# A change to a kernel

A Trainium2 kernel in Tile. Each change is traced through the code before it is run; then its result is given, and at the end why.

## The inputs

From the reference program:

~~~python
D_MODEL = 2048
BATCH = 1
SEQ = 256
DEPTH = 2
CHUNK = 64
LEFT_CHUNKS = 8
BAND = (LEFT_CHUNKS + 1) * CHUNK
MAX_REL = 128
N_MEM = 256
MIX_WIDTH = D_MODEL
A_WIDTH = MIX_WIDTH // 2
A_HEADS = 8
A_HEAD_DIM = A_WIDTH // A_HEADS
B_WIDTH = MIX_WIDTH // 4
B_HEADS = 4
B_DV = B_WIDTH // B_HEADS
B_DK = B_DV // 2
B_KEY_WIDTH = B_HEADS * B_DK
GATE_RANK = 16
GATE_TAU = 16.0
M_WIDTH = MIX_WIDTH // 4
M_HEADS = 4
M_HEAD_DIM = M_WIDTH // M_HEADS
IN_SPLITS = (A_WIDTH, A_WIDTH, A_WIDTH, A_WIDTH,
             B_KEY_WIDTH, B_KEY_WIDTH, B_WIDTH, B_WIDTH, GATE_RANK,
             M_WIDTH, M_WIDTH)
IN_WIDTH = sum(IN_SPLITS)
VALUE_SPLITS = (2, 6)
DEEPNORM_ALPHA = (2.0 * DEPTH) ** 0.25
DEEPNORM_BETA = (8.0 * DEPTH) ** -0.25
LN_EPS = 1e-5
RMS_EPS = 1e-6
NEG_INF = -1e30
kernel_name = "hybrid_chunk_attn_gla_mem_deepnorm"
_drawn_inputs = setup_inputs
def setup_inputs(seed: int = 0) -> dict:
    key = jax.random.key(seed)
    ks = jax.random.split(key, 12)
    f32 = jnp.float32
    x = jax.random.normal(ks[0], (BATCH, SEQ, D_MODEL), f32)
    mem = jax.random.normal(ks[1], (N_MEM, D_MODEL), f32)[None].repeat(BATCH, axis=0) \
        + 0.1 * jax.random.normal(ks[2], (BATCH, N_MEM, D_MODEL), f32)
    col_scale = jnp.concatenate([
        jnp.full((n,), DEEPNORM_BETA if i in VALUE_SPLITS else 1.0, f32) for i, n in enumerate(IN_SPLITS)])
    w_in = jax.random.normal(ks[3], (DEPTH, D_MODEL, IN_WIDTH), f32) * (D_MODEL ** -0.5) * col_scale
    a_rel_bias = 0.1 * jax.random.normal(ks[4], (DEPTH, A_HEADS, 2 * MAX_REL + 1), f32)
    b_gate_w = jax.random.normal(ks[5], (DEPTH, GATE_RANK, B_KEY_WIDTH), f32) * (GATE_RANK ** -0.5)
    b_gate_b = 0.1 * jax.random.normal(ks[6], (DEPTH, B_KEY_WIDTH), f32)
    b_norm_g = 1.0 + 0.02 * jax.random.normal(ks[7], (DEPTH, B_DV), f32)
    kv_scale = jnp.concatenate([jnp.ones((M_WIDTH,), f32), jnp.full((M_WIDTH,), DEEPNORM_BETA, f32)])
    w_mem_kv = jax.random.normal(ks[8], (DEPTH, D_MODEL, 2 * M_WIDTH), f32) * (D_MODEL ** -0.5) * kv_scale
    w_out = jax.random.normal(ks[9], (DEPTH, MIX_WIDTH, D_MODEL), f32) * (MIX_WIDTH ** -0.5) * DEEPNORM_BETA
    ln_g = 1.0 + 0.02 * jax.random.normal(ks[10], (DEPTH, D_MODEL), f32)
    ln_b = 0.02 * jax.random.normal(ks[11], (DEPTH, D_MODEL), f32)
    return {"x": x, "mem": mem, "w_in": w_in, "a_rel_bias": a_rel_bias, "b_gate_w": b_gate_w,
            "b_gate_b": b_gate_b, "b_norm_g": b_norm_g, "w_mem_kv": w_mem_kv, "w_out": w_out,
            "ln_g": ln_g, "ln_b": ln_b}
def setup_inputs(seed=0):
    import zlib
    import numpy as np
    out = dict(_drawn_inputs(seed))
    spreads = {}
    factors = {'mem': 7.456,
     'a_rel_bias': 8.0,
     'b_gate_w': 3.844,
     'b_gate_b': 8.0,
     'b_norm_g': 8.0,
     'w_mem_kv': 6.515}
    for name, (base, spread) in spreads.items():
        noise = np.random.default_rng([zlib.crc32(name.encode()), seed]).standard_normal(out[name].shape)
        drawn = base * np.exp(spread * noise) if base else spread * noise
        out[name] = __import__('jax').numpy.asarray(drawn.astype(out[name].dtype))
    for name, factor in factors.items():
        out[name] = (out[name] * factor).astype(out[name].dtype)
    return out
~~~

## The kernel

This version passes the check below. Parts that the changes do not touch are left out, as marked.

~~~python
import math
from contextlib import ExitStack
import concourse.bass as bass
import concourse.tile as tile
from concourse import mybir
from concourse._compat import with_exitstack
F32 = mybir.dt.float32
F32R = mybir.dt.float32r
I32 = mybir.dt.int32
U8 = mybir.dt.uint8
AF = mybir.ActivationFunctionType
ALU = mybir.AluOpType
AX = mybir.AxisListType
P = 128
D = 2048
T = 256
L = 2
CH = 64
NEG = -1e30
ALPHA = (2.0 * L) ** 0.25
LN_EPS = 1e-5
RMS_EPS = 1e-6
SCALE = P ** -0.5
LEVELS = (32, 16, 8, 4, 2, 1)
VISITS = ((-1, 0), (1, 2), (3, 4), (5,))
PART_B = "WB" * 12
PART_A = "TW" * 16
QUARTERS = (3, 2)
OUT_B = ("BBBOBOBBKBKBOB", "BBKBKBKBKB")
OUT_A = ("TKTK" + "TO" * 10 + "OOO", "TK" * 4 + "TO" * 4 + "OOOO")
G_MK, G_MV, G_BQK, G_AQ0, G_AK0, G_AQ1, G_AK1, G_MQ, G_BZ, G_AZ0, G_AZ1, G_MZ, G_WO = range(13)
HI_AHEAD, LO_AHEAD, RAWS = 3, 2, 4
SUM_AHEAD, FIRST_SUM_AHEAD = 10, 20
ZEROS = 22
FILL = 5
AHEAD = 4000
class Load:
    def __init__(self, src, shape, home=None, quarter=None):
        self.src, self.shape, self.home, self.quarter = src, shape, home, quarter
        self.raw = self.hi = self.lo = self.room = None
        self.parts = None
        self.plus = None
        self.behind = None
# ... lines 44 to 50 left out
):
    nc = tc.nc
    pe, dve, act, pool, sp = nc.tensor, nc.vector, nc.scalar, nc.gpsimd, nc.sync
    ctx.enter_context(tc.manual_schedule(engines={mybir.EngineType.PE, mybir.EngineType.SP}))
    def enter(name, bufs=1, **kw):
        return ctx.enter_context(tc.tile_pool(name=name, bufs=bufs, **kw))
# ... lines 57 to 60 left out
    hd = enter("hd", 1)
# ... lines 62 to 64 left out
    ps = psp.tile([P, 8, 512], F32, name="ps")
    uid = [0]
    def nm(s):
        uid[0] += 1
        return f"{s}_{uid[0]}"
    def mm(o, l, r, start, stop):
        pe.matmul(o, l, r, start=start, stop=stop, skip_group_check=True)
    def scratch(shape, dtype=F32):
        return sc.tile(shape, dtype, name=nm("sc"), tag="sc")
    def small(shape, tag, bufs=1):
        return sm.tile(shape, F32, name=nm(tag), tag=tag, bufs=bufs)
    def gated():
        return hd.tile([P, 2, T], F32, name=nm("sz"), tag="sz", bufs=2)
    waiting, active, aside, done, now = [], [], [], set(), [0]
    def step(among, e):
        among.remove(e)
        after = next(e[0], None)
        if after is None:
            done.add(e[0])
        else:
            among.append((e[0], now[0] + after))
    def tick():
        now[0] += 1
        for among in (aside, active):
            while among is active and waiting and len(active) < 2:
                active.append((waiting.pop(0), 0))
            for e in [e for e in among if e[1] <= now[0]]:
                step(among, e)
    def beside(gens):
        aside.extend((g, now[0] + 1) for g in gens)
    def finish(gens):
        while not all(g in done for g in gens):
            tick()
    free = [4, 5, 6, 7]
    def banks(n):
        while len(free) < n:
            yield 1
        return [free.pop(0) for _ in range(n)]
    def release(*bs):
        free.extend(bs)
    loads = []
    memq = [[] for _ in range(L)]
    xq = [[] for _ in range(L)]
    diff = [[] for _ in range(L)]
    def plan():
        for l in range(L):
            def keys(p, group=G_MK):
                g = w512[l, group].rearrange("(h q) p n -> q p h n", h=2)
                return Load(g[p // 2, :, :, p % 2 * 512:p % 2 * 512 + 512], (2, 512))
            def add_sums(b11, b12, b21, b22, n, pattern, beside):
                sums = []
                for q in range(len(b11)):
                    for k, d in enumerate(Load(None, (2, n)) for _ in range(4)):
                        d.sum = (q, k)
                        d.parts = [[(0, b11[q]), (1, b12[q])], [(2, b22[q])], [], [(3, b21[q])]][k]
                        sums.append(d)
                left = iter(sums)
                for c in pattern:
                    if c != "T":
                        loads.append(next(beside[c]))
                        continue
                    d = next(left)
                    d.at = len(loads)
                    if d.sum[0] and d.sum[1] < 2:
                        i = d.sum[0] * 4 - 4
                        d.behind = (sums[i + 2].at, sums[i + 1].at) if d.sum[1] == 0 else (sums[i + 3].at, sums[i + 2].at)
                    if d.sum[1] < 2:
                        early.append(d)
                    loads.append(d)
            def group(g, kp, n):
                loads.extend(Load(g[i], (kp, n)) for i in range(16 // kp))
            for p in range(8):
                if p % 2 == 0:
                    loads.append(Load(memT[p // 2], (4, T), "res" if l == 0 else None, (memq[l], p // 2)))
                loads.append(Load(w512[l, G_MV, p], (2, 512)))
                if p:
                    loads.append(keys(p - 1))
            loads.append(keys(7))
            for p in range(8):
                if l == 0 and p < 4:
                    loads.append(Load(xT[p], (4, T), "res", (xq[l], p)))
                if p == 4:
                    break
                loads.append(Load(w512[l, G_BQK, p], (4, 256)))
            stream = iter([Load(w512[l, g, p], (4, 256)) for g in (G_BQK, G_AQ0, G_AK0, G_AQ1) for p in range(8)][4:])
            b11, b12, b21, b22 = ([w388[l, n, 2 * q + k] for q in range(4)] for k, n in ((0, 0), (0, 1), (1, 0), (1, 1)))
            plain = iter([Load(b, (2, 388)) for b in b11 + b22 + b21])
            loads.extend(next(stream if c == "W" else plain) for c in PART_B)
            add_sums(b11, b12, b21, b22, 388, PART_A, dict(W=stream))
            group(w388[l, 2], 2, 388)
            loads.extend(stream)
            group(w388[l, 3], 2, 388)
            for g in (G_AK1, G_MQ, G_BZ, G_AZ0, G_AZ1, G_MZ):
                loads.extend(keys(p, g) if g == G_BZ else Load(w512[l, g, p], (4, 256)) for p in range(8))
            u, kq = [w512[l, G_WO + n] for n in range(2)], QUARTERS[l]
            b11, b12, b21, b22 = ([u[n][2 * q + k] for q in range(kq)] for k, n in ((0, 0), (0, 1), (1, 0), (1, 1)))
            last3 = [w256[l].rearrange("h q p n -> q p h n")[p // 2, :, :, p % 2 * 512:p % 2 * 512 + 512] for p in range(8)]
            plain = iter([Load(b, (2, 512)) for b in b11 + b22 + b21])
            kept = iter([Load(u[n][p], (2, 512)) for n in (1, 0) for p in range(2 * kq, 8)])
            others = iter([Load(w512[l, G_WO + 2, p], (2, 512)) for p in range(8)] +
                          ([] if l == L - 1 else [Load(b, (2, 512)) for b in last3]))
            beside = dict(B=plain, K=kept, O=others)
            loads.extend(next(beside[c]) for c in OUT_B[l])
            add_sums(b11, b12, b21, b22, 512, OUT_A[l], beside)
            if l == L - 1:
                for p, b in enumerate(last3):
                    home = ("asv", "mk", "mv", "qk", "qk")[p - 3] if p >= 3 else None
                    loads.append(Load(b, (2, 512), home))
                    if home:
                        loads[-1].room = p
    def operand():
        return opp.tile([P, 4, 2, T], F32R, name=nm("x"), tag="x")
    terms, rooms, early = [], [], []
    def room(p):
        if p == 3:
            rooms.append(opp.tile([P, 2, 2, 512], F32, name=nm("room"), tag="x"))
        return rooms[0][:, p - 3] if p < 5 else per.tile([P, 2, 512], F32, name=nm("raw"), tag=f"yr{p - 4}")
    def start_load(d):
        kp, n = d.shape
        if d.parts is not None:
            q, k = d.sum
            if q == k == 0:
                terms[:] = [pool_.tile([P, 2, n], F32, name=nm("term"), tag=tag) for pool_, tag in
                            ([(hd, "st"), (hd, "qb"), (hd, "term")] if n == 388 else [(per, "mk0"), (per, "mk1"), (per, "mv0")])] + [None]
            for i, src in d.parts:
                if i == 3:
                    terms[3] = wp.tile([P, kp, n], F32, name=nm("raw"), tag="raw")
# ... lines 192 to 196 left out
        else:
            d.raw = room(d.room) if d.room else wp.tile([P, kp, n], F32, name=nm("raw"), tag="raw")
        sp.dma_start(d.raw, d.src if len(d.src.shape) == 3 else d.src.rearrange("p (k n) -> p k n", k=kp))
    def weight_tiles(d):
        kp, n = d.shape
        if d.home in ("mk", "mv"):
            return [per.tile([P, kp, n], F32R, name=nm("w"), tag=f"{d.home}{i}") for i in range(2)]
        if d.home == "qk":
            return [hd.tile([P, kp, n], F32R, name=nm("w"), tag="qk", bufs=4) for i in range(2)]
        return per.tile([P, 2, kp, n], F32R, name=nm("w"), tag="asv").rearrange("p h k n -> h p k n")
    def high(d):
# ... lines 208 to 213 left out
        else:
            kp, n = d.shape
            d.hi = wp.tile([P, kp, n], F32R, name=nm("wh"), tag="wh", bufs=4)
# ... lines 217 to 220 left out
    def low(d):
        if d.lo is None:
            kp, n = d.shape
            d.lo = wp.tile([P, kp, n], F32R, name=nm("wl"), tag="wl", bufs=3)
        with tc.high_priority(AHEAD):
            in_order(dve.tensor_tensor(d.lo, d.raw, d.hi.bitcast(F32), op=ALU.subtract))
    def behind(instruction):
        tc.keep_in_program_order(instruction)
    def in_order(instruction):
        tc.stamp_issue_order_token(instruction.ins, "weights")
    memory = []
    at = dict(dma=0, hi=0, lo=0, use=0, sum=0)
    def raws(i):
        return sum(1 for d in loads[at["lo"]:i] if ringed(d))
    def ringed(d):
        return d.home != "res" and not d.room and (d.parts is None or d.sum[1] == 3)
# ... lines 237 to 267 left out
    def take():
        while loads[at["use"]].quarter:
            at["use"] += 1
        u = at["use"]
        at["use"] += 1
        advance(u + 1 + HI_AHEAD, u + 1 + LO_AHEAD)
        return loads[u].hi, loads[u].lo
    def zeros(engine, n=512):
        z = wp.tile([P, 2, 512], F32R, name=nm("wh"), tag="wh", bufs=4)[:, 0, :n]
        engine.memset(z.bitcast(F32), 0.0)
        return z
    begun = []
    def later(instruction):
        sync = mybir.DependencyInfo(mybir.DependencyClass.Sync, mybir.DependencyReason.DATA)
        tc.add_manual_dep(instruction.ins, begun[0].name, sync, reason="behind the first weights")
    def begin():
# ... lines 284 to 288 left out
        for w in ws:
            w.raw = wp.tile([P, 2, 512], F32, name=nm("raw"), tag="raw")
            w.hi = wp.tile([P, 2, 512], F32R, name=nm("wh"), tag="wh", bufs=4)
            w.lo = wp.tile([P, 2, 512], F32R, name=nm("wl"), tag="wl", bufs=3)
        one = nc.const_aps.tensor(1.0, [P, 256], mybir.dt.bfloat16)
        whole = slice(None)
        first, second = slice(0, 256), slice(256, 512)
# ... lines 296 to 308 left out
    def stationary(a, w, x, j, start, stop):
        wh, wl = w
        hi, both = x[:, j, 0], x[:, j].rearrange("p h t -> p (h t)")
        for i in range(2):
            mm(ps[:, a + i], wh[:, i * P:(i + 1) * P], both, start, False)
        for i in range(2):
            mm(ps[:, a + i, T:], wl[:, i * P:(i + 1) * P], hi, False, stop)
    def moving(o, t, w, x, j, start, stop):
        wh, wl = w
        ts = slice(t * P, (t + 1) * P)
        mm(o, x[:, j, 0, ts], wh, start, False)
        mm(o, x[:, j, 1, ts], wh, False, False)
        mm(o, x[:, j, 0, ts], wl, False, stop)
    side = [0]
    def pair():
        side[0] = 2 - side[0]
        return side[0]
    def ws_pieces(l, put, after=None, first=None):
        for half in range(2):
            a = pair() if half or first is None else first
            for p in range(4):
                w = take()
                for j in range(4):
                    stationary(a, [v[:, j] for v in w], xq[l][p], j, p == j == 0, p == j == 3)
                if after:
                    after(half, p)
                if p == 3:
                    v = ps[:, a:a + 2].rearrange("p b (h t) -> p b h t", h=2)
                    put(half * 2, v[:, :, 0], v[:, :, 1])
                tick()
                yield
    def run(pieces, n=None):
        for _ in range(n) if n else iter(int, 1):
            if next(pieces, pieces) is pieces:
                return
    def differences(z0, z1, s24, s1, s3):
        a11, a21, a12, a22 = z0[:, :, :P], z0[:, :, P:], z1[:, :, :P], z1[:, :, P:]
        raw = hd.tile([P, 4, 2, P], F32, name=nm("raw"), tag="qb")
        dve.tensor_tensor(raw[:, 0], a22, a21, op=ALU.subtract)
        dve.tensor_tensor(raw[:, 2], a11, raw[:, 0], op=ALU.add)
        dve.tensor_tensor(raw[:, 3], a12, raw[:, 2], op=ALU.subtract)
        dve.tensor_tensor(raw[:, 1], a11, a21, op=ALU.subtract)
        parts(s24[:, 0], s24[:, 1], raw[:, 2:])
        parts(s1[:, 0], s1[:, 1], raw[:, 0])
        parts(s3[:, 0], s3[:, 1], raw[:, 1])
        return [(x[:, 0], x[:, 1]) for x in (s1, s24[:, :, 0], s3, s24[:, :, 1])]
    def x_differences(l, q, z0, z1):
        s24 = per.tile([P, 2, 2, 2, P], F32R, name=nm("s24"), tag=f"yr{q}")
        diff[l].append(differences(z0, z1, s24, *(scratch([P, 2, 2, P], F32R) for _ in range(2))))
    def quarter(o, a, start, stop):
        wh, wl = take()
        for kk in range(2):
            ah, al = (x[:, kk] for x in a)
            mm(o, ah, wh[:, kk], start and kk == 0, False)
            mm(o, al, wh[:, kk], False, False)
            mm(o, ah, wl[:, kk], False, stop and kk == 1)
    def block(x, t, k):
        v = x[:, k * 2:k * 2 + 2, :, t * P:(t + 1) * P]
        return v[:, :, 0], v[:, :, 1]
    def plain_products(l, asv, n1, n2):
        for q in range(4):
            quarter(ps[:, 7, :388], block(xq[l][q], 0, 0), q == 0, False)
            if q == 3:
                act.copy(asv[:, 1, n1], ps[:, 7, :388])
            tick()
            yield
        for q in range(4):
            quarter(ps[:, 6, :388], diff[l][q][3], q == 0, q == 3)
            if q == 3:
                act.copy(asv[:, 0, n2], ps[:, 6, :388])
            tick()
            yield
        for q in range(4):
            quarter(ps[:, 7, :388], block(xq[l][q], 0, 1), False, q == 3)
            if q == 3:
                act.copy(asv[:, 0, n1], ps[:, 7, :388])
            tick()
            yield
    def sum_products(l, asv, n1, n2):
        q5, q7, q6, q4 = (ps[:, b, :388] for b in (4, 5, 6, 7))
        for q in range(4):
            s1, s2, s3, s4 = diff[l][q]
            for o, a in ((q5, s1), (q7, s3), (q6, s2), (q4, block(xq[l][q], 1, 1))):
                quarter(o, a, q == 0, q == 3)
                if q == 3 and o is q4:
                    c12, c21, c22 = asv[:, 0, n2], asv[:, 1, n1], asv[:, 1, n2]
                    dve.tensor_tensor(c22, q6, c21, op=ALU.subtract)
                    dve.tensor_tensor(c21, q7, c22, op=ALU.subtract)
                    dve.tensor_tensor(c21, c21, q4, op=ALU.add)
                    dve.tensor_tensor(c22, c22, q5, op=ALU.subtract)
                    dve.tensor_tensor(c12, c12, c22, op=ALU.add)
                    dve.tensor_tensor(c22, c22, q7, op=ALU.subtract)
                tick()
                yield
    def columned(v, kk, split, h=slice(0, 2)):
        return v[:, h, kk * 256:(kk + 1) * 256] if split else v[:, kk]
    def banked(o, split):
        return o.rearrange("p (h n) -> p h n", h=2) if split else o
    def as_pieces(x, n, put, split=False):
        a = pair()
        for p in range(8):
            w = take()
            for kk in range(2):
                for t in range(2):
                    kt = p * 2 + kk
                    moving(banked(ps[:, a + t, :n], split), t, [columned(v, kk, split) for v in w], x[kt // 4], kt % 4, kt == 0, kt == 15)
            if p == 7:
                put(ps[:, a:a + 2, :n])
            tick()
            yield
    def total(dst, a, b, scale=1.0):
        act.mul(dst, b, scale)
        dve.scalar_tensor_tensor(dst, a, scale, dst, op0=ALU.mult, op1=ALU.add)
    def parts(hi, lo, src):
        act.copy(hi, src)
        dve.tensor_tensor(lo, src, hi.bitcast(F32), op=ALU.subtract)
# ... lines 425 to 427 left out
        act.activation(u, src, AF.Sqrt, bias=eps[:, 0:1] if epsc == LN_EPS else eps[:, 1:2])
# ... lines 429 to 438 left out
    def gla_inputs(l):
        gb = small([P, 2], "gb")
        ng = small([P, 1], "ng")
        raw = hd.tile([P, 256], F32, name=nm("gws"), tag="pairs0")
        for q in range(3):
            later(pool.dma_start(raw[32 * q:32 * q + 16], gate_w[l]))
            behind(act.copy(gw[32 * q:32 * q + 16], raw[32 * q:32 * q + 16]))
        behind(dve.tensor_tensor(gw[64:80], raw[64:80], gw[64:80].bitcast(F32), op=ALU.subtract))
        later(pool.dma_start(gb, gate_b[l]))
        later(pool.dma_start(ng, norm_g[l]))
        return gb, ng
    def gla(gb, ng, gq, gk, asv, yraw, gate):
        gqf = gq.rearrange("p b t -> p (b t)")
        gkf = gk.rearrange("p b t -> p (b t)")
        pairs = [hd.tile([P, 4, CH], F32, name=nm("pairs"), tag=f"pairs{par}") for par in range(2)]
# ... lines 454 to 472 left out
        act.activation(na, na, AF.Ln, bias=1.0)
        reset = scratch([P, 512])
        pool.memset(reset, 1.0)
        pool.memset(chunks(reset)[:, :, 0:1], 0.0)
        yield 3
        dve.scalar_tensor_tensor(xx, xx, 0.0, na, op0=ALU.min, op1=ALU.subtract)
        qb = hd.tile([P, 2, 512], F32, name=nm("qb"), tag="qb")
        qe, b_ = qb[:, 0], qb[:, 1]
# ... lines 481 to 486 left out
        def distance(lev):
            s = LEVELS[lev]
            bm = b_.rearrange("p (g c) -> p g c", c=2 * s)
            dd = scratch([P, 512])
            dve.tensor_tensor(dd.rearrange("p (g c) -> p g c", c=2 * s), bm,
                              bm[:, :, s - 1:s].to_broadcast([P, 512 // (2 * s), 2 * s]), op=ALU.subtract)
            act.activation(dd, dd, AF.Abs)
            act.activation(dd, dd, AF.Exp, scale=-1.0 / 16)
            return dd
        def decayed(dd):
            kl = scratch([P, 512])
            dve.tensor_tensor(kl, gkf, dd, op=ALU.mult)
            dve.tensor_tensor(dd, gqf, dd, op=ALU.mult)
            return kl, dd
# ... lines 501 to 505 left out
        dve.tensor_tensor(qe, gqf, eb, op=ALU.mult)
        yield 1
        ready = [(gkf, gqf), decayed(dd)]
        yield 3
        kdT = yraw[:, 0:2].rearrange("p h (g c) -> p (h g) c", c=P)
        st = hd.tile([P, 3, 2, P], F32, name=nm("st"), tag="st")
        for v, levels in enumerate(VISITS):
# ... lines 513 to 560 left out
            if not last:
# ... lines 562 to 564 left out
                    yield 1
                    ready.append(decayed(dd))
                    yield 1
                yield 1
        yield 1
        on = [scratch([P, 4, P]) for _ in range(2)]
        ms = small([P, 8], "ms")
# ... lines 572 to 614 left out
        for par in range(2):
            pt, = yield from banks(1)
            for t in range(2):
                for b in range(2):
                    pe.transpose(ps[:, pt, b * T + t * P:b * T + (t + 1) * P], on[par][:, t * 2 + b], ident)
            y = yraw.rearrange("p (b e) t -> p e b t", e=2)[:, par]
            act.activation(y, ps[:, pt].rearrange("p (b t) -> p b t", b=2), AF.Copy, scale=ng[:, 0:1])
            release(pt)
    def a_head(h, load_bias, bias, q, k, asv, y):
        if h + 2 < 8:
            load_bias(h + 2)
        pb, = yield from banks(1)
        mm(ps[:, pb, 0:128], q[:, 0:128], k[:, 0:128], True, True)
        mm(ps[:, pb, 128:384], q[:, 128:256], k, True, True)
        s = scratch([P, 384])
        dve.scalar_tensor_tensor(s, ps[:, pb, :384], SCALE, bias[h], op0=ALU.mult, op1=ALU.add)
        release(pb)
        mx = small([P, 2], "mx", 4)
        zs = small([P, 2], "zs", 4)
        own = (slice(0, 128), slice(128, 384))
        for t in range(2):
            dve.tensor_reduce(mx[:, t:t + 1], s[:, own[t]], AX.X, ALU.max, negate=True)
        for t in range(2):
            act.activation(s[:, own[t]], s[:, own[t]], AF.Exp, bias=mx[:, t:t + 1], accum_out=zs[:, t:t + 1])
        yield 1
        dve.reciprocal(zs, zs)
        for t in range(2):
            dve.tensor_scalar(s[:, own[t]], s[:, own[t]], zs[:, t:t + 1], None, op0=ALU.mult)
        yield 3
        pt, = yield from banks(1)
        for i in range(3):
            pe.transpose(ps[:, pt, i * P:(i + 1) * P], s[:, i * P:(i + 1) * P], ident)
        pT = scratch([P, 384])
        act.copy(pT, ps[:, pt, :384])
        release(pt)
        yield 2
        po, = yield from banks(1)
        v0 = 528 + h * P
        mm(ps[:, po, 0:256], asv[:, 0, v0:v0 + P], pT[:, 0:256], True, False)
        mm(ps[:, po, 128:256], asv[:, 1, v0:v0 + P], pT[:, 256:384], False, True)
        act.copy(y, ps[:, po, :256])
        release(po)
        yield 1
    def m_head(h, q, mk, mv, y):
        pb, = yield from banks(1)
        for t in range(2):
            o = ps[:, pb, t * 256:(t + 1) * 256]
            qh, ql = (x[:, h, t * P:(t + 1) * P] for x in q)
            kh, kl = (x[:, h] for x in mk)
            mm(o, qh, kh, True, False)
            mm(o, ql, kh, False, False)
            mm(o, qh, kl, False, True)
        mx = small([P, 2], "mx", 4)
        zs = small([P, 2], "zs", 4)
        dve.tensor_reduce(mx, ps[:, pb].rearrange("p (t m) -> p t m", t=2), AX.X, ALU.max, negate=True)
        dve.tensor_scalar(mx, mx, SCALE, None, op0=ALU.mult)
        s = scratch([P, 2, 256])
        for t in range(2):
            act.activation(s[:, t], ps[:, pb, t * 256:(t + 1) * 256], AF.Exp, bias=mx[:, t:t + 1], scale=SCALE, accum_out=zs[:, t:t + 1])
        release(pb)
        yield 1
        dve.reciprocal(zs, zs)
        for t in range(2):
            dve.tensor_scalar(s[:, t], s[:, t], zs[:, t:t + 1], None, op0=ALU.mult)
        yield 2
        pt, = yield from banks(1)
        for m in range(2):
            for t in range(2):
                pe.transpose(ps[:, pt, m * 256 + t * P:m * 256 + (t + 1) * P], s[:, t, m * P:(m + 1) * P], ident)
        ph, pl = scratch([P, 2, 256], F32R), scratch([P, 2, 256], F32R)
        parts(ph, pl, ps[:, pt].rearrange("p (m t) -> p m t", m=2))
        release(pt)
        yield 2
        po, = yield from banks(1)
        for m in range(2):
            vh, vl = (x[:, m, h * P:(h + 1) * P] for x in mv)
            mm(ps[:, po, 0:256], vh, ph[:, m], m == 0, False)
            mm(ps[:, po, 0:256], vl, ph[:, m], False, False)
            mm(ps[:, po, 0:256], vh, pl[:, m], False, m == 1)
        act.copy(y, ps[:, po, :256])
        release(po)
        yield 1
    def columns(n):
        return slice(n * 512, (n + 1) * 512)
    def add_residual(t, cs, acc, chunk):
        r = res[:, t, cs]
        dve.scalar_tensor_tensor(r, r, ALPHA, acc, op0=ALU.mult, op1=ALU.add)
        if chunk is not None:
            dve.bn_stats(stats[:, t, chunk], r)
    def gain_rows(l, rows):
        for n in range(4):
            pair_ = []
            for a in (ln_g, ln_b):
                pair_.append(scratch([P, 512]))
                sp.dma_start(pair_[-1], a[l:l + 1, columns(n)].to_broadcast([P, 512]))
                if a is ln_b:
                    rows.append(pair_)
                yield 2
# ... lines 713 to 746 left out
    def norm_residual(l):
        for n in range(4):
            for a, op in ((ln_g, ALU.mult), (ln_b, ALU.add)):
                row = scratch([P, 512])
                sp.dma_start(row, a[l:l + 1, columns(n)].to_broadcast([P, 512]))
                for t in range(2):
                    r = res[:, t, columns(n)]
                    dve.tensor_tensor(r, r, row, op=op)
            yield 6
    def norm_vectors():
        pt, = yield from banks(1)
        pe.transpose(ps[:, pt, :P], lng, ident)
        act.copy(lnt, ps[:, pt, :32].rearrange("p (a k) -> p a k", a=2))
        release(pt)
# ... lines 761 to 787 left out
    def out_unit(yq, ydiff, kq, rows):
        r11, r12, r21, r22 = (res[:, t, columns(n)] for t in range(2) for n in range(2))
        tmp = hd.tile([P, 512], F32, name=nm("tmp"), tag="term")
        x0 = pair()
        open_ = set()
        def first(b):
            new = b not in open_
            open_.add(b)
            return new
        def plain():
            for q in range(kq):
                quarter(ps[:, x0], block(yq[q], 0, 0), first(x0), False)
# ... lines 800 to 811 left out
        def kept():
            for n in (1, 0):
                for p in range(2 * kq, 8):
# ... lines 815 to 824 left out
                    yield
        def sums():
            dve.scalar_tensor_tensor(r12, r12, ALPHA, ps[:, 6], op0=ALU.mult, op1=ALU.add)
            open_.remove(6)
# ... lines 829 to 848 left out
        return dict(B=plain(), K=kept(), T=sums())
    res = per.tile([P, 2, D], F32, name="res")
    stats = per.tile([P, 2, 5, 6], F32, name="stats")
    eps = cst.tile([P, 2], F32, name="eps")
    ident = cst.tile([P, P], F32, name="ident")
    lmask = cst.tile([P, 6, CH], U8, name="lmask")
    eye = cst.tile([P, CH], F32, name="eye")
    lnt = cst.tile([P, 2, 16], F32, name="lnt")
    lng = cst.tile([P, P], F32, name="lng")
    gw = cst.tile([P, 256], F32R, name="gw")
    lrT = cst.tile([P, 256], F32R, name="lrT")
# ... lines 860 to 863 left out
    gens = []
    for l in range(L):
        last = l == L - 1
        mk = [per.tile([P, 4, T], F32R, name=nm("mk"), tag=f"mk{i}") for i in range(2)]
        mv = [per.tile([P, 2, 512], F32R, name=nm("mv"), tag=f"mv{i}") for i in range(2)]
# ... lines 869 to 897 left out
        gq = hd.tile([P, 2, T], F32, name=nm("gq"), tag="gq")
        gk = hd.tile([P, 2, T], F32, name=nm("gk"), tag="gk")
        free[:] = []
        if l == 0:
            pool.memset(gw.bitcast(F32), 0.0)
            pool.memset(lrT.bitcast(F32), 0.0)
        gp = gla_inputs(l)
        asv = per.tile([P, 2, 1552], F32, name=nm("asv"), tag="asv")
        bias = {}
        def values(i):
            run(as_pieces(xq[l], 388, lambda acc: act.copy(asv[:, :, i * 388:(i + 1) * 388], acc)))
        def put_gla(i, a, b):
            total(gk if i else gq, a, b, 1.0 if i else 0.125)
        def heads(first=None):
            t = hd.tile([P, 4, T], F32, name=nm("qk"), tag="qk", bufs=4)
            qk.append(t)
            return ws_pieces(l, lambda i, a, b: total(t[:, i:i + 2], a, b))
        def stream():
            yield from ws_pieces(l, put_gla, None, 4)
            for _ in range(3):
                yield from heads()
        qk, wide = [], stream()
        def spread(i):
            if i % 2 and i < 8:
                z = res.rearrange("p t (s j n) -> p (t s) j n", s=2, j=4)[:, i // 2]
                x_differences(l, i // 2, z[:, 0:2], z[:, 2:4])
        for q in range(4):
            run(wide, 1)
            if l == 0:
                spread(q)
        n1, n2 = slice(0, 388), slice(388, 776)
        narrow = plain_products(l, asv, n1, n2)
        for i, c in enumerate(PART_B):
            run(wide if c == "W" else narrow, 1)
            if l == 0 and c == "W":
                spread(4 + i // 2)
        narrow = sum_products(l, asv, n1, n2)
        if l == 0:
            sp.dma_start(ident, ident_d)
            lm = hd.tile([P, 6, CH], I32, name="lm", tag="sz", bufs=2)
            sp.dma_start(lm, lmask_d)
            pool.memset(lng, 0.0)
            sp.dma_start(lng[0:16], ln_g[0:1].rearrange("o (k p) -> (o k) p", p=P))
            sp.dma_start(lng[16:32], ln_b[0:1].rearrange("o (k p) -> (o k) p", p=P))
            dve.tensor_copy(lmask, lm)
            dve.tensor_tensor(eye, ident[:, :CH], ident[:, CH:], op=ALU.add)
        for c in PART_A:
            run(wide if c == "W" else narrow, 1)
        yraw = [per.tile([P, 4, T], F32, name=nm("yr"), tag=f"yr{i}") for i in range(4)]
        free[:] = [4, 5, 6, 7]
        def load_bias(h):
            bias[h] = hd.tile([P, 384], F32, name=nm("bias"), tag="bias", bufs=3)
            sp.dma_start(bias[h], relw[l, h])
        def add_heads(i):
            q, k = qk[i * 2:i * 2 + 2]
            gens.append([a_head(i * 4 + h, load_bias, bias, q[:, h], k[:, h], asv, yraw[1 + i][:, h]) for h in range(4)])
            waiting.extend(gens[-1])
        def residual():
            for t in range(2):
                for n in range(2):
                    cs = slice(n * 1024, n * 1024 + 1024)
                    sp.dma_start(res[:, t, cs], xn[t * P:(t + 1) * P, cs])
                    yield 3
        load_bias(0)
        load_bias(1)
        z_gate = []
        gens = [[gla(*gp, gq, gk, asv, yraw[0], z_gate)]]
        others = [] if l else [residual(), norm_vectors()]
        beside(gens[0] + others)
        values(2)
        add_heads(0)
        run(wide)
        values(3)
        run(heads())
        add_heads(1)
        q = [hd.tile([P, 4, T], F32R, name=nm("mq"), tag="qk", bufs=4) for _ in range(2)]
        def put_mq(i, a, b):
            tmp = gated()
            total(tmp, a, b)
            parts(q[0][:, i:i + 2], q[1][:, i:i + 2], tmp)
        run(ws_pieces(l, put_mq))
        if l:
            others = [norm_residual(l - 1)]
            beside(others)
        gens.append([m_head(h, q, mk, mv, yraw[3][:, h]) for h in range(4)])
        waiting.extend(gens[-1])
        memory[:] = gens[-1]
        yq, ydiff = [], []
        def split_y(i, j):
            if j == 0:
                yq.append(operand())
            parts(yq[i][:, j:j + 2, 0], yq[i][:, j:j + 2, 1], yraw[i][:, j:j + 2])
        def cut_y(half, p):
            if half == 1 and p < 3:
                split_y(p + 1, 0)
                if p < 2:
                    split_y(p + 1, 2)
        def put_gate(acc):
            while not z_gate:
                tick()
            z = hd.tile([P, 2, 512], F32, name=nm("z"), tag="qb")
            act.activation(z, acc, AF.Silu)
            z_gate.append(z)
        run(as_pieces(xq[l], 512, put_gate, True))
        for i in range(1, 4):
            def gate(j, a, b):
                sz = gated()
                total(sz, a, b)
                act.activation(sz, sz, AF.Silu)
                if i == 1 and j == 0:
                    finish(gens[0])
                    split_y(0, 0)
                    split_y(0, 2)
                finish(gens[i])
                dve.tensor_tensor(yraw[i][:, j:j + 2], sz, yraw[i][:, j:j + 2], op=ALU.mult)
                if i == 3 and j == 2:
                    split_y(3, 2)
                q = i - 1 if j == 2 else 2
                if 0 <= q < QUARTERS[l] and (j == 2 and i < 3 or j == 0 and i == 3):
                    finish(gens[min(i + 1, 3)])
                    s24, s13 = [hd.tile([P, 2, 2, 2, P], F32R, name=nm("s"), tag="qk", bufs=4) for _ in range(2)] if q < 2 else \
                        per.tile([P, 2, 2, 2, 2, P], F32R, name=nm("s"), tag="asv").rearrange("p a h s k t -> a p h s k t")
                    ydiff.append(differences(yraw[q][:, 0:2], yraw[q][:, 2:4], s24, s13[:, 0], s13[:, 1]))
            run(ws_pieces(l, gate, cut_y if i == 3 else None))
        finish([others[0]])
        if last:
            rows = []
            beside([gain_rows(l, rows)])
            gbrow = per.tile([2, 1024], F32, name="gbrow", tag="yr0")
            pool.dma_start(gbrow[0:1], ln_g[l:l + 1, :1024])
            pool.dma_start(gbrow[1:2], ln_b[l:l + 1, :1024])
        def put_out(n):
            def put(acc):
                for t in range(2):
                    add_residual(t, columns(n), acc[:, t], n)
                if n == 2:
                    act.activation(small([P, 1], "ahead"), stats[:, 1, 2, 0:1], AF.Sqrt)
            return put
        def others():
            yield from as_pieces(yq, 512, put_out(2))
            if not last:
                yield from as_pieces(yq, 512, put_out(3), True)
# ... lines 1040 to 1077 left out
    def kmajor(a):
        return np.ascontiguousarray(a.T.reshape(4, 4, P, T).transpose(0, 2, 1, 3))
    def pack(w):
        n = w.shape[1]
        return w.reshape(8, 2, P, n).transpose(0, 2, 1, 3).reshape(8, P, 2 * n)
    def halves(w):
        return w.reshape(4, 4, P, 2, 256).transpose(3, 0, 2, 1, 4).reshape(8, P, 1024)
    korder = np.r_[1024:1536, 0:512, 512:1024, 1536:2048]
    w512 = np.empty((L, 15, 8, P, 1024), np.float32)
    w256 = np.empty((L, 2, 4, P, 1024), np.float32)
    w388 = np.empty((L, 4, 8, P, 776), np.float32)
# ... lines 1089 to 1092 left out
        w512[l, G_MK] = halves(w_kv[l][:, :512])
        w512[l, G_MV] = pack(w_kv[l][:, 512:])
# ... lines 1095 to 1113 left out
    ident = np.eye(P, dtype=np.float32)
    i = np.arange(CH)
    lm = np.empty((2, CH, 6, CH), np.int32)
    for n, sz in enumerate(LEVELS):
        same = (i[:, None] // (2 * sz)) == (i[None, :] // (2 * sz))
        lm[:, :, n] = same & ((i[:, None] // sz) != (i[None, :] // sz))
    lm = lm.reshape(P, 6, CH)
# ... lines 1121 to 1129 left out
def kernel(**inputs):
# ... lines 1131 to 1134 left out
    args = [
        nc.dram_tensor(n, a.shape, mybir.dt.from_np(a.dtype), kind="ExternalInput").ap()
        for n, a in arrays.items()
    ]
    args.append(nc.dram_tensor("out", (T, D), F32, kind="ExternalOutput").ap())
# ... lines 1140 to 1144 left out
~~~

## The check

Each version is built for the chip and then run in the instruction-level simulator with its race detector on. The run must end, and the outputs must be finite and agree with the reference within bounds. A version can fail by a data race, a semaphore race, a deadlock, NaN or inf, wrong values, a read of memory that it has not written, or a refusal by the build. The simulator fills memory that was never written with NaN and refuses most reads of bytes that still belong to an earlier tile. Tile gives a tile its slot at its first write; tiles of one tag take their slots in the order in which the code first writes them, while other ready work may be reordered; a deadlock over slots is found when the kernel is built.

## Change 1, to the kernel above

~~~diff
--- before.py
+++ after.py
@@ -23,9 +23,9 @@
 SCALE = P ** -0.5
 LEVELS = (32, 16, 8, 4, 2, 1)
 VISITS = ((-1, 0), (1, 2), (3, 4), (5,))
-PART_B = "WB" * 12
-PART_A = "TW" * 16
+PART_V = (("WB" * 6 + "WBB" * 3, "TWTWTTW" * 4), ("BBBBWBBBBWBBBBW", "TWTWTTW" * 4))
 QUARTERS = (3, 2)
+OUT_K = (0, 1, 2, 3, 6, 7, 4, 5)
 OUT_B = ("BBBOBOBBKBKBOB", "BBKBKBKBKB")
 OUT_A = ("TKTK" + "TO" * 10 + "OOO", "TK" * 4 + "TO" * 4 + "OOOO")
 G_MK, G_MV, G_BQK, G_AQ0, G_AK0, G_AQ1, G_AK1, G_MQ, G_BZ, G_AZ0, G_AZ1, G_MZ, G_WO = range(13)
@@ -111,14 +111,14 @@
             def keys(p, group=G_MK):
                 g = w512[l, group].rearrange("(h q) p n -> q p h n", h=2)
                 return Load(g[p // 2, :, :, p % 2 * 512:p % 2 * 512 + 512], (2, 512))
-            def add_sums(b11, b12, b21, b22, n, pattern, beside):
-                sums = []
+            def add_sums(b11, b12, b21, b22, n, pattern, beside, sums):
+                first = len(sums)
                 for q in range(len(b11)):
                     for k, d in enumerate(Load(None, (2, n)) for _ in range(4)):
-                        d.sum = (q, k)
+                        d.sum = (first // 4 + q, k)
                         d.parts = [[(0, b11[q]), (1, b12[q])], [(2, b22[q])], [], [(3, b21[q])]][k]
                         sums.append(d)
-                left = iter(sums)
+                left = iter(sums[first:])
                 for c in pattern:
                     if c != "T":
                         loads.append(next(beside[c]))
@@ -131,8 +131,6 @@
                     if d.sum[1] < 2:
                         early.append(d)
                     loads.append(d)
-            def group(g, kp, n):
-                loads.extend(Load(g[i], (kp, n)) for i in range(16 // kp))
             for p in range(8):
                 if p % 2 == 0:
                     loads.append(Load(memT[p // 2], (4, T), "res" if l == 0 else None, (memq[l], p // 2)))
@@ -146,26 +144,25 @@
                 if p == 4:
                     break
                 loads.append(Load(w512[l, G_BQK, p], (4, 256)))
-            stream = iter([Load(w512[l, g, p], (4, 256)) for g in (G_BQK, G_AQ0, G_AK0, G_AQ1) for p in range(8)][4:])
-            b11, b12, b21, b22 = ([w388[l, n, 2 * q + k] for q in range(4)] for k, n in ((0, 0), (0, 1), (1, 0), (1, 1)))
-            plain = iter([Load(b, (2, 388)) for b in b11 + b22 + b21])
-            loads.extend(next(stream if c == "W" else plain) for c in PART_B)
-            add_sums(b11, b12, b21, b22, 388, PART_A, dict(W=stream))
-            group(w388[l, 2], 2, 388)
-            loads.extend(stream)
-            group(w388[l, 3], 2, 388)
-            for g in (G_AK1, G_MQ, G_BZ, G_AZ0, G_AZ1, G_MZ):
+            stream = iter([Load(w512[l, g, p], (4, 256)) for g in (G_BQK, G_AQ0, G_AK0, G_AQ1, G_AK1) for p in range(8)][4:])
+            sums = []
+            for v, (plains, added) in enumerate(PART_V):
+                b11, b12, b21, b22 = ([w388[l, v * 2 + n, 2 * q + k] for q in range(4)] for k, n in ((0, 0), (0, 1), (1, 0), (1, 1)))
+                plain = iter([Load(b, (2, 388)) for b in b11 + b22 + b21])
+                loads.extend(next(stream if c == "W" else plain) for c in plains)
+                add_sums(b11, b12, b21, b22, 388, added, dict(W=stream), sums)
+            for g in (G_MQ, G_AZ0, G_BZ, G_MZ, G_AZ1):
                 loads.extend(keys(p, g) if g == G_BZ else Load(w512[l, g, p], (4, 256)) for p in range(8))
-            u, kq = [w512[l, G_WO + n] for n in range(2)], QUARTERS[l]
+            u, kq = [[w512[l, G_WO + n, p] for p in OUT_K] for n in range(3)], QUARTERS[l]
             b11, b12, b21, b22 = ([u[n][2 * q + k] for q in range(kq)] for k, n in ((0, 0), (0, 1), (1, 0), (1, 1)))
-            last3 = [w256[l].rearrange("h q p n -> q p h n")[p // 2, :, :, p % 2 * 512:p % 2 * 512 + 512] for p in range(8)]
+            last3 = [w256[l].rearrange("h q p n -> q p h n")[p // 2, :, :, p % 2 * 512:p % 2 * 512 + 512] for p in OUT_K]
             plain = iter([Load(b, (2, 512)) for b in b11 + b22 + b21])
             kept = iter([Load(u[n][p], (2, 512)) for n in (1, 0) for p in range(2 * kq, 8)])
-            others = iter([Load(w512[l, G_WO + 2, p], (2, 512)) for p in range(8)] +
+            others = iter([Load(b, (2, 512)) for b in u[2]] +
                           ([] if l == L - 1 else [Load(b, (2, 512)) for b in last3]))
             beside = dict(B=plain, K=kept, O=others)
             loads.extend(next(beside[c]) for c in OUT_B[l])
-            add_sums(b11, b12, b21, b22, 512, OUT_A[l], beside)
+            add_sums(b11, b12, b21, b22, 512, OUT_A[l], beside, [])
             if l == L - 1:
                 for p, b in enumerate(last3):
                     home = ("asv", "mk", "mv", "qk", "qk")[p - 3] if p >= 3 else None
@@ -474,7 +471,7 @@
         reset = scratch([P, 512])
         pool.memset(reset, 1.0)
         pool.memset(chunks(reset)[:, :, 0:1], 0.0)
-        yield 3
+        yield 2
         dve.scalar_tensor_tensor(xx, xx, 0.0, na, op0=ALU.min, op1=ALU.subtract)
         qb = hd.tile([P, 2, 512], F32, name=nm("qb"), tag="qb")
         qe, b_ = qb[:, 0], qb[:, 1]
@@ -506,7 +503,7 @@
         dve.tensor_tensor(qe, gqf, eb, op=ALU.mult)
         yield 1
         ready = [(gkf, gqf), decayed(dd)]
-        yield 3
+        yield 2
         kdT = yraw[:, 0:2].rearrange("p h (g c) -> p (h g) c", c=P)
         st = hd.tile([P, 3, 2, P], F32, name=nm("st"), tag="st")
         for v, levels in enumerate(VISITS):
@@ -565,7 +562,8 @@
                     yield 1
                     ready.append(decayed(dd))
                     yield 1
-                yield 1
+                if v == 0:
+                    yield 1
         yield 1
         on = [scratch([P, 4, P]) for _ in range(2)]
         ms = small([P, 8], "ms")
@@ -620,12 +618,13 @@
             y = yraw.rearrange("p (b e) t -> p e b t", e=2)[:, par]
             act.activation(y, ps[:, pt].rearrange("p (b t) -> p b t", b=2), AF.Copy, scale=ng[:, 0:1])
             release(pt)
-    def a_head(h, load_bias, bias, q, k, asv, y):
+    def a_head(h, load_bias, bias, scored, q, k, asv, y):
         if h + 2 < 8:
             load_bias(h + 2)
         pb, = yield from banks(1)
         mm(ps[:, pb, 0:128], q[:, 0:128], k[:, 0:128], True, True)
         mm(ps[:, pb, 128:384], q[:, 128:256], k, True, True)
+        scored.append(h)
         s = scratch([P, 384])
         dve.scalar_tensor_tensor(s, ps[:, pb, :384], SCALE, bias[h], op0=ALU.mult, op1=ALU.add)
         release(pb)
@@ -640,21 +639,20 @@
         dve.reciprocal(zs, zs)
         for t in range(2):
             dve.tensor_scalar(s[:, own[t]], s[:, own[t]], zs[:, t:t + 1], None, op0=ALU.mult)
-        yield 3
+        yield 2
         pt, = yield from banks(1)
         for i in range(3):
             pe.transpose(ps[:, pt, i * P:(i + 1) * P], s[:, i * P:(i + 1) * P], ident)
         pT = scratch([P, 384])
         act.copy(pT, ps[:, pt, :384])
         release(pt)
-        yield 2
+        yield 1 if h < 4 else 2
         po, = yield from banks(1)
         v0 = 528 + h * P
         mm(ps[:, po, 0:256], asv[:, 0, v0:v0 + P], pT[:, 0:256], True, False)
         mm(ps[:, po, 128:256], asv[:, 1, v0:v0 + P], pT[:, 256:384], False, True)
         act.copy(y, ps[:, po, :256])
         release(po)
-        yield 1
     def m_head(h, q, mk, mv, y):
         pb, = yield from banks(1)
         for t in range(2):
@@ -693,7 +691,6 @@
             mm(ps[:, po, 0:256], vh, pl[:, m], False, m == 1)
         act.copy(y, ps[:, po, :256])
         release(po)
-        yield 1
     def columns(n):
         return slice(n * 512, (n + 1) * 512)
     def add_residual(t, cs, acc, chunk):
@@ -903,9 +900,7 @@
             pool.memset(lrT.bitcast(F32), 0.0)
         gp = gla_inputs(l)
         asv = per.tile([P, 2, 1552], F32, name=nm("asv"), tag="asv")
-        bias = {}
-        def values(i):
-            run(as_pieces(xq[l], 388, lambda acc: act.copy(asv[:, :, i * 388:(i + 1) * 388], acc)))
+        bias, scored = {}, []
         def put_gla(i, a, b):
             total(gk if i else gq, a, b, 1.0 if i else 0.125)
         def heads(first=None):
@@ -914,7 +909,7 @@
             return ws_pieces(l, lambda i, a, b: total(t[:, i:i + 2], a, b))
         def stream():
             yield from ws_pieces(l, put_gla, None, 4)
-            for _ in range(3):
+            for _ in range(4):
                 yield from heads()
         qk, wide = [], stream()
         def spread(i):
@@ -925,32 +920,34 @@
             run(wide, 1)
             if l == 0:
                 spread(q)
-        n1, n2 = slice(0, 388), slice(388, 776)
-        narrow = plain_products(l, asv, n1, n2)
-        for i, c in enumerate(PART_B):
-            run(wide if c == "W" else narrow, 1)
-            if l == 0 and c == "W":
-                spread(4 + i // 2)
-        narrow = sum_products(l, asv, n1, n2)
-        if l == 0:
-            sp.dma_start(ident, ident_d)
-            lm = hd.tile([P, 6, CH], I32, name="lm", tag="sz", bufs=2)
-            sp.dma_start(lm, lmask_d)
-            pool.memset(lng, 0.0)
-            sp.dma_start(lng[0:16], ln_g[0:1].rearrange("o (k p) -> (o k) p", p=P))
-            sp.dma_start(lng[16:32], ln_b[0:1].rearrange("o (k p) -> (o k) p", p=P))
-            dve.tensor_copy(lmask, lm)
-            dve.tensor_tensor(eye, ident[:, :CH], ident[:, CH:], op=ALU.add)
-        for c in PART_A:
-            run(wide if c == "W" else narrow, 1)
+        for v, (plains, added) in enumerate(PART_V):
+            n1, n2 = (slice(n * 388, n * 388 + 388) for n in (v * 2, v * 2 + 1))
+            narrow = plain_products(l, asv, n1, n2)
+            for i, c in enumerate(plains):
+                run(wide if c == "W" else narrow, 1)
+                if l == v == 0 and c == "W":
+                    spread(4 + i // 2)
+            narrow = sum_products(l, asv, n1, n2)
+            if l == v == 0:
+                sp.dma_start(ident, ident_d)
+                lm = hd.tile([P, 6, CH], I32, name="lm", tag="sz", bufs=2)
+                sp.dma_start(lm, lmask_d)
+                pool.memset(lng, 0.0)
+                sp.dma_start(lng[0:16], ln_g[0:1].rearrange("o (k p) -> (o k) p", p=P))
+                sp.dma_start(lng[16:32], ln_b[0:1].rearrange("o (k p) -> (o k) p", p=P))
+                dve.tensor_copy(lmask, lm)
+                dve.tensor_tensor(eye, ident[:, :CH], ident[:, CH:], op=ALU.add)
+            for c in added:
+                run(wide if c == "W" else narrow, 1)
+        run(wide)
         yraw = [per.tile([P, 4, T], F32, name=nm("yr"), tag=f"yr{i}") for i in range(4)]
         free[:] = [4, 5, 6, 7]
         def load_bias(h):
             bias[h] = hd.tile([P, 384], F32, name=nm("bias"), tag="bias", bufs=3)
             sp.dma_start(bias[h], relw[l, h])
         def add_heads(i):
-            q, k = qk[i * 2:i * 2 + 2]
-            gens.append([a_head(i * 4 + h, load_bias, bias, q[:, h], k[:, h], asv, yraw[1 + i][:, h]) for h in range(4)])
+            aq, ak = qk[i * 2:i * 2 + 2]
+            gens.append([a_head(i * 4 + h, load_bias, bias, scored, aq[:, h], ak[:, h], asv, yraw[1 + 2 * i][:, h]) for h in range(4)])
             waiting.extend(gens[-1])
         def residual():
             for t in range(2):
@@ -964,13 +961,9 @@
         gens = [[gla(*gp, gq, gk, asv, yraw[0], z_gate)]]
         others = [] if l else [residual(), norm_vectors()]
         beside(gens[0] + others)
-        values(2)
         add_heads(0)
-        run(wide)
-        values(3)
-        run(heads())
-        add_heads(1)
-        q = [hd.tile([P, 4, T], F32R, name=nm("mq"), tag="qk", bufs=4) for _ in range(2)]
+        mq = operand()
+        q = [mq[:, :, 0], mq[:, :, 1]]
         def put_mq(i, a, b):
             tmp = gated()
             total(tmp, a, b)
@@ -979,13 +972,14 @@
         if l:
             others = [norm_residual(l - 1)]
             beside(others)
-        gens.append([m_head(h, q, mk, mv, yraw[3][:, h]) for h in range(4)])
+        gens.append([m_head(h, q, mk, mv, yraw[2][:, h]) for h in range(4)])
         waiting.extend(gens[-1])
         memory[:] = gens[-1]
+        add_heads(1)
         yq, ydiff = [], []
         def split_y(i, j):
             if j == 0:
-                yq.append(operand())
+                yq.append(operand() if i else mq)
             parts(yq[i][:, j:j + 2, 0], yq[i][:, j:j + 2, 1], yraw[i][:, j:j + 2])
         def cut_y(half, p):
             if half == 1 and p < 3:
@@ -998,13 +992,12 @@
             z = hd.tile([P, 2, 512], F32, name=nm("z"), tag="qb")
             act.activation(z, acc, AF.Silu)
             z_gate.append(z)
-        run(as_pieces(xq[l], 512, put_gate, True))
         for i in range(1, 4):
             def gate(j, a, b):
                 sz = gated()
                 total(sz, a, b)
                 act.activation(sz, sz, AF.Silu)
-                if i == 1 and j == 0:
+                if i == 2 and j == 0:
                     finish(gens[0])
                     split_y(0, 0)
                     split_y(0, 2)
@@ -1012,13 +1005,16 @@
                 dve.tensor_tensor(yraw[i][:, j:j + 2], sz, yraw[i][:, j:j + 2], op=ALU.mult)
                 if i == 3 and j == 2:
                     split_y(3, 2)
-                q = i - 1 if j == 2 else 2
-                if 0 <= q < QUARTERS[l] and (j == 2 and i < 3 or j == 0 and i == 3):
-                    finish(gens[min(i + 1, 3)])
+                q = (i * 4 + j) // 2 - 4
+                if 0 <= q < QUARTERS[l]:
+                    while len(scored) < (8 if q else 4):
+                        tick()
                     s24, s13 = [hd.tile([P, 2, 2, 2, P], F32R, name=nm("s"), tag="qk", bufs=4) for _ in range(2)] if q < 2 else \
                         per.tile([P, 2, 2, 2, 2, P], F32R, name=nm("s"), tag="asv").rearrange("p a h s k t -> a p h s k t")
                     ydiff.append(differences(yraw[q][:, 0:2], yraw[q][:, 2:4], s24, s13[:, 0], s13[:, 1]))
             run(ws_pieces(l, gate, cut_y if i == 3 else None))
+            if i == 1:
+                run(as_pieces(xq[l], 512, put_gate, True))
         finish([others[0]])
         if last:
             rows = []
~~~

### Trace

1. Hunks in order.
- Constants: `PART_V` replaces `PART_B`/`PART_A`; `OUT_K` is new.
- `add_sums` takes a shared `sums` list, so `d.sum[0]` continues across calls; `group` goes.
- `plan` streams five 256-wide groups, runs both value halves through the sum scheme (w388 index 0 to 3), and reorders the tail to MQ, AZ0, BZ, MZ, AZ1. WO blocks are permuted.
- `gla`, `a_head` and `m_head` have fewer yields; `scored` is new.
- Layer body: two passes over `PART_V`, banks 4 to 7, asv columns 0 to 1551.
- `mq = operand()` (tag "x") replaces two "qk" tiles and later becomes `yq[0]`. yraw[2] now holds memory heads, yraw[3] attention heads 4 to 7.
- `gate`: new `q` formula; a tick loop on `scored`; BZ runs after i = 1.

2. Does the load order equal the take order? Pass 0 has 9 W and 12 B, then 16 T and 12 W. Pass 1 has 3 W and 12 B, then 16 T and 12 W. W totals 36. The loader's `stream` holds 5*8 - 4 = 36. The consumer has 8 `put_gla` pieces plus 4*8 head pieces, less the 4 run first, so 36. `run(wide)` then only ends the generator. The counts agree. The tail also agrees: MQ, gate i = 1 (AZ0), `if i == 1: run(as_pieces(... put_gate` (BZ), gate 2 (MZ), gate 3 (AZ1).

3. Are the differences ready for pass 0? `spread(4 + i // 2)` on W at i = 0, 2, 4, 6 gives 4 to 7, so `diff` q = 3 exists before the B at i = 7. The first use of `diff[l][q][3]` is the fifth B, i = 9. Later W at 12, 15, 18 give 10, 11, 13, stopped by `i < 8`. In pass 1 the differences are read again. They lie in "sc" and "yr{q}"; nothing printed between the passes calls `scratch`, and `yraw` is made only after `run(wide)`. Closed.

4. Shared terms. `if q == k == 0` allocates "st", "qb", "term" once; pass 1 starts at q = 4 and keeps them. For q = 4, `i = 12`, so `behind` names sums[14] and sums[13], whose `at` was set in pass 0. The list therefore has to be shared, and it is. Could the terms' "qb" be written before the q = 3 `raw` of `differences`, also "qb", at piece 6? The first T moves from offset 24 to 21. The start rule sits in `advance`, which is left out. With `SUM_AHEAD` 10 the start is near piece 10, after `spread(7)`. A lead of 20 would already have started near piece 3 or 4 in the version that passes. This stays a small unseen risk.

5. PSUM between passes. Pass 1's first `quarter(ps[:, 7, :388], ..., q == 0, False)` has start true while DVE may still read bank 7 as `q4`. Those reads come earlier in the code on the same tile, so the generated semaphores order them. The middle run on bank 7 keeps start false after the copy, which accumulates. The Trainium skill's page on PSUM says such a matmul adds where the bit is set, and that a synchronised read mid-group is allowed. asv columns 776:1164 and 1164:1552 are written before `a_head` reads from 528 on.

6. Row permutation. `korder` puts B, A0, A1, M in blocks 01, 23, 45, 67. yraw is now gla, A0, M, A1, so blocks 0, 1, 2, 3, 6, 7, 4, 5 are needed, which is `OUT_K`. It is applied to `u` for n = 0, 1, 2 and to `last3`; homes go by position. `yraw[1 + 2 * i]` gives 1 and 3. `gens` becomes gla, A0, M, A1, so `finish(gens[i])` matches `yraw[i]`. `memory[:] = gens[-1]` runs before `add_heads(1)`, so it names the memory heads.

7. `mq` is overwritten by `split_y(0, ...)` at i == 2, j == 0, before `finish(gens[2])` in the same call. Could a memory head still have its score matmuls ahead? Then it would read yraw data. Ticks, with banks free: heads 0 and 1 start at 1 and end at 5; heads 2 and 3 run 6 to 10. MQ takes ticks 1 to 8, then memory heads are queued. M0 and M1 start at 11 and end at 16; M2 and M3 score at 17. AZ0 covers 9 to 16, BZ 17 to 24, and MZ's first gate comes after tick 27. The scores are ten ticks early, and `finish(gens[0])` can only add ticks. Gla's bank use is partly left out. A head lacking a bank retries every tick, and ten ticks of starvation would be needed. It closes on the printed counts, with this reservation.

8. Slots of "qk". The four tiles are AQ0, AK0, AQ1, AK1. `q = (i * 4 + j) // 2 - 4` gives -2, -1 (i = 1), 0, 1 (i = 2), 2, 3 (i = 3). At q = 0 `finish(gens[1])` has issued the scores of heads 0 to 3, which frees two tiles. At q = 1 `while len(scored) < (8 if q else 4)` ticks until heads 4 to 7 have issued theirs. They can start because memory heads were finished at j = 0. At q = 2 the "asv" tile follows `finish(gens[3])`, so the last value reads are issued. yraw[0] is complete after `finish(gens[0])`, yraw[1] after i = 1, yraw[2] after i = 2 j = 2. Each precedes its `differences`.

9. "x" slots. The earlier code took `yq[0]` while all four xq were live, so a fifth slot exists; `mq` takes it sooner, after memory operands are spent. `yq.append(operand() if i else mq)` adds none. `parts` into `mq[:, :, 0]` and `mq[:, :, 1]` has the strided form used for yq: ScalarE and VectorE writing SBUF, which is legal.

10. Scratch pressure. Heads now start beside gla from tick 1, and at l = 1 `norm_residual` overlaps both. Heads hold at most two "sc" tiles each across a yield. Gla's total and the pool's count are left out. An SP row load waiting on a slot would be released by matmuls a couple of ticks later, and weights are taken three pieces ahead. No cycle can be shown.

11. z gate. `put_gate` ticks until gla marks `z_gate`; gla runs aside and needs no later piece in any printed line. `finish(gens[0])` comes at i == 2, after BZ. The removed final `yield 1` of heads comes after `release(po)`, so all work is already issued.

12. Weighing. No certain fault appears. The riskiest access is the overwrite of `mq` as `yq[0]`, closed by the tick count of step 7. Lesser doubts are a slot deadlock over "sc" or "qb" behind left-out lines. The forecast is a pass.

Verdict before the run: it passes the check (chance of passing: 77 in 100).

### Result

The version passed the check.

## Why change 1 passed

A near version read memory that it had not written, or went out of bounds:

~~~text
RuntimeError: Attempt to read data for sbuf tensor asv_73_526 (id: 88) accessed memory that's partially uninitialized
~~~

From that version to this one:

~~~diff
--- before.py
+++ after.py
@@ -24,5 +24,5 @@
 LEVELS = (32, 16, 8, 4, 2, 1)
 VISITS = ((-1, 0), (1, 2), (3, 4), (5,))
-PART_V = (("WB" * 6 + "WBB" * 3, "TWTWTTW" * 4), ("BBWBBBBWBBBBW", "TWTWTTW" * 4))
+PART_V = (("WB" * 6 + "WBB" * 3, "TWTWTTW" * 4), ("BBBBWBBBBWBBBBW", "TWTWTTW" * 4))
 QUARTERS = (3, 2)
 OUT_K = (0, 1, 2, 3, 6, 7, 4, 5)
~~~

The easiest place to break is the second entry of `PART_V`. The rule comes from the code: `plain_products` yields 3 loops of 4 pieces, and its last result, `act.copy(asv[:, 0, n1], ps[:, 7, :388])`, happens only in piece 12. `narrow = sum_products(l, asv, n1, n2)` then drops the generator, finished or not.

Here `"BBBBWBBBBWBBBBW"` holds 12 B and 3 W, so in pass 1 all three copies run. The near string, `"BBWBBBBWBBBBW"`, holds 10 B and 3 W. Pieces 4 and 8 still write `asv[:, 1, n1]` and `asv[:, 0, n2]`, but piece 12 never runs. `plan` reads the same string, so loads and takes still match and no shift of weights reveals the loss. `sum_products` never touches `asv[:, 0, n1]`, so half 0 of columns 776 to 1163 stays unwritten.

Attention head 0 reads columns 528 to 655, which are written. Head 1 reads 656 to 783, of which 776 to 783 are not, which fits "partially uninitialized" for an `asv` tile. The message does not name the reader; head 1 is the likely one.

On a chip. No chip run of this version is shown, and a pass in the simulator leaves that open.

The trace in hindsight. The forecast was right. The deciding count stands in step 2, "3 W and 12 B", and step 5 states that columns 776:1164 are written before `a_head` reads. Neither compares 12 with the 3 × 4 pieces of `plain_products`. Step 2's match of 36 W against 36 loads would hold for the near version too, so it alone does not close the risk.

Steps 4, 7 and 10 rested partly on left-out lines: the start rule in `advance`, gla's use of banks, and the size of the "sc" pool. Step 4's start "near piece 10" was a guess. The pass settles those doubts for the checker: no slot deadlock over "qb" or "sc", and no wrong values from `mq` reused as `yq[0]`.

To carry over. When a pattern string drives a generator that is then dropped, count each letter against the generator's yields, and find which result its last piece writes. A loader reading the same string will agree with a string that is too short.
